# A change to a kernel

A Trainium2 kernel in raw Bass. Each change is traced through the code before it is run; then its result is given, and at the end why.

## The inputs

From the reference program:

~~~python
D_MODEL = 1024
BATCH = 1
SEQ = 1024
DEPTH = 1
MLA_HEADS = 8
MLA_NOPE = 64
MLA_ROPE = 32
MLA_V = 64
MLA_Q_RANK = 256
MLA_KV_RANK = 128
ROPE_THETA = 10000.0
DIFF_HEADS = 4
DIFF_HEAD_DIM = 64
DIFF_V = 2 * DIFF_HEAD_DIM
T5_BUCKETS = 32
T5_MAX_DIST = 128
N_EXPERTS = 32
TOP_K = 4
D_EXPERT = 1024
SWIGLU_LIMIT = 7.0
SWIGLU_ALPHA = 1.702
Q_BLOCK = 128
EXPERT_BLOCK = 128
NORM_EPS = 1e-5
NEG_INF = -1e30
OFF_KV = MLA_Q_RANK
OFF_DQ = OFF_KV + MLA_KV_RANK + MLA_ROPE
OFF_DK = OFF_DQ + DIFF_HEADS * 2 * DIFF_HEAD_DIM
OFF_DV = OFF_DK + DIFF_HEADS * 2 * DIFF_HEAD_DIM
OFF_GATE = OFF_DV + DIFF_HEADS * DIFF_V
IN_TOTAL = OFF_GATE + 2 * D_MODEL
IN_SPLITS = (OFF_KV, OFF_DQ, OFF_DK, OFF_DV, OFF_GATE)
kernel_name = "hybrid_mla_diffattn_t5_moe"
_drawn_inputs = setup_inputs
def setup_inputs(seed: int = 0) -> dict:
    key = jax.random.key(seed)
    ks = jax.random.split(key, 24)
    f32 = jnp.float32
    def nrm(k, shape, scale):
        return jax.random.normal(k, shape, f32) * scale
    mla_q_out = MLA_HEADS * (MLA_NOPE + MLA_ROPE)
    mla_kv_out = MLA_HEADS * (MLA_NOPE + MLA_V)
    x = jax.random.normal(ks[0], (BATCH, SEQ, D_MODEL), f32)
    offset = jax.random.randint(ks[1], (BATCH, 1), 0, 4096, dtype=jnp.int32)
    positions = (offset + jnp.arange(SEQ, dtype=jnp.int32)[None, :]).astype(jnp.int32)
    return {
        "x": x,
        "positions": positions,
        "norm_mix": 1.0 + nrm(ks[2], (DEPTH, D_MODEL), 0.02),
        "w_in": nrm(ks[3], (DEPTH, D_MODEL, IN_TOTAL), D_MODEL ** -0.5),
        "mla_q_norm": 1.0 + nrm(ks[4], (DEPTH, MLA_Q_RANK), 0.02),
        "w_q_b": nrm(ks[5], (DEPTH, MLA_Q_RANK, mla_q_out), MLA_Q_RANK ** -0.5),
        "mla_kv_norm": 1.0 + nrm(ks[6], (DEPTH, MLA_KV_RANK), 0.02),
        "w_kv_b": nrm(ks[7], (DEPTH, MLA_KV_RANK, mla_kv_out), MLA_KV_RANK ** -0.5),
        "diff_lambda": nrm(ks[8], (DEPTH, 4, DIFF_HEAD_DIM), 0.1),
        "diff_subln": 1.0 + nrm(ks[9], (DEPTH, DIFF_V), 0.02),
        "rel_bias": nrm(ks[10], (T5_BUCKETS, DIFF_HEADS), 0.5),
        "w_up_mla": nrm(ks[11], (DEPTH, MLA_HEADS * MLA_V, D_MODEL), (MLA_HEADS * MLA_V) ** -0.5),
        "w_up_diff": nrm(ks[12], (DEPTH, DIFF_HEADS * DIFF_V, D_MODEL), (DIFF_HEADS * DIFF_V) ** -0.5),
        "w_out": nrm(ks[13], (DEPTH, D_MODEL, D_MODEL), D_MODEL ** -0.5),
        "norm_ffn": 1.0 + nrm(ks[14], (DEPTH, D_MODEL), 0.02),
        "w_router": nrm(ks[15], (DEPTH, D_MODEL, N_EXPERTS), D_MODEL ** -0.5),
        "b_router": nrm(ks[16], (DEPTH, N_EXPERTS), 0.01),
        "w1": nrm(ks[17], (DEPTH, N_EXPERTS, D_MODEL, 2 * D_EXPERT), D_MODEL ** -0.5),
        "b1": nrm(ks[18], (DEPTH, N_EXPERTS, 2 * D_EXPERT), 0.02),
        "w2": nrm(ks[19], (DEPTH, N_EXPERTS, D_EXPERT, D_MODEL), D_EXPERT ** -0.5),
        "b2": nrm(ks[20], (DEPTH, N_EXPERTS, D_MODEL), 0.02),
        "norm_final": 1.0 + nrm(ks[21], (D_MODEL,), 0.02),
    }
def setup_inputs(seed=0):
    import zlib
    import numpy as np
    out = dict(_drawn_inputs(seed))
    spreads = {}
    factors = {'mla_q_norm': 4.626,
     'mla_kv_norm': 4.683,
     'b1': 16.43,
     'b2': 18.856,
     'norm_final': 20.755,
     'diff_subln': 16.491,
     'b_router': 3.928,
     'norm_ffn': 4.101}
    for name, (base, spread) in spreads.items():
        noise = np.random.default_rng([zlib.crc32(name.encode()), seed]).standard_normal(out[name].shape)
        drawn = base * np.exp(spread * noise) if base else spread * noise
        out[name] = __import__('jax').numpy.asarray(drawn.astype(out[name].dtype))
    for name, factor in factors.items():
        out[name] = (out[name] * factor).astype(out[name].dtype)
    return out
~~~

## The kernel

This version passes the check below. Parts that the changes do not touch are left out, as marked.

~~~python
from contextlib import ExitStack
import numpy as np
import concourse.bass as bass
from concourse import mybir
F32 = mybir.dt.float32
I32 = mybir.dt.int32
U32 = mybir.dt.uint32
ALU = mybir.AluOpType
ACT = mybir.ActivationFunctionType
AX = mybir.AxisListType.X
P = 128
SEQ = 1024
D = 1024
KT = D // P
TT = SEQ // P
HALF = 512
EPS = 1e-5
NEG = -1e30
MLA_HEADS, NOPE, ROPE, MLA_V = 8, 64, 32, 64
# ... lines 20 to 36 left out
JH = JOB // P
# ... lines 38 to 76 left out
def rope_rows():
    half = np.arange(0, ROPE, 2, dtype=np.float32) / np.float32(ROPE)
    f = np.tile(np.power(np.float32(10000.0), -half), 2 * P // ROPE)
# ... lines 80 to 95 left out
class Since:
    def __init__(self, sem, count):
        self.sem, self.count = sem, count
class Chain:
    def __init__(self, eng, sem, base=0):
        self.eng, self.sem, self.n = eng, sem, base
# ... lines 102 to 117 left out
    g.sem = lambda name: ctx.enter_context(nc.semaphore(name))
# ... lines 119 to 122 left out
    g.before = g.sb("before", [P, P])
# ... lines 124 to 159 left out
def bank(g, b, n=1):
    return g.banks[:, b * HALF:(b + n) * HALF]
DV_EARLY = 3
def stage_front(g, io):
# ... lines 164 to 174 left out
    projected, lat_out, lat_sq, lat_sum, lat_root, lat_done = (
        g.sem(n) for n in ("projected", "lat_out", "lat_sq", "lat_sum", "lat_root", "lat_done"))
    row_made, row_out, row_moved, row_flipped, bias_made, bias_masked = (
        g.sem(n) for n in ("row_made", "row_out", "row_moved", "row_flipped", "bias_made", "bias_masked"))
    g.row_made, g.row_out = row_made, row_out
    g.lat_sq, g.lat_out = lat_sq, lat_out
    value_made, value_out, angles, trig, steps = (
        g.sem(n) for n in ("value_made", "value_out", "angles", "trig", "latent_steps"))
# ... lines 183 to 200 left out
    with nc.Block() as block:
        @block.sync
        def _(sp):
# ... lines 204 to 207 left out
            half = ROPE // 2
            for to, col, n in ((0, OFF_KR, ROPE), (ROPE, OFF_KR + half, half), (ROPE + half, OFF_KR, half)):
# ... lines 210 to 332 left out
        def _(dve):
# ... lines 334 to 364 left out
            def argument(quarter, out):
                chain.step(nc.vector.tensor_scalar(turns_i, angle, 1.0 / turn, quarter, ALU.mult, ALU.add))
                chain.step(nc.vector.tensor_copy(turns, turns_i))
                src = angle
                for part in (part1, part2, part3):
                    chain.step(nc.vector.scalar_tensor_tensor(out=out, in0=turns, scalar=-float(part), in1=src, op0=ALU.mult, op1=ALU.add))
                    src = out
                chain.step(nc.vector.tensor_scalar(out, out, quarter * turn, limit, ALU.add, ALU.min))
# ... lines 373 to 375 left out
            for m in range(3):
# ... lines 377 to 381 left out
                if m == 1:
                    argument(0.25, arg_cos)
                    dve.sem_inc(angles, 1)
# ... lines 385 to 398 left out
            chain.step(nc.vector.tensor_tensor(kr, kr, rot, ALU.add))
# ... lines 400 to 435 left out
def move_pair_biases(g, io, pool):
# ... lines 437 to 441 left out
    with pool.Fori(0, TT) as i:
        for n in range(1 + DIFF_HEADS):
            pool.wait_ge(g.general_steps, GENERAL_STEPS * i + (3 + 2 + n * (1 + 2 * (BUCKETS - 1))))
            pool.sem_inc(g.carried, 1)
            pool.dma_start(io.pair_bias[n, bass.ds(i * P, P), :], v.acc if n else v.mask).then_inc(g.general_dma, 16)
            pool.wait_ge(g.general_dma, GENERAL_OUT * i + (GENERAL_IN + 16 * (n + 1)))
            pool.sem_inc(g.carried, 1)
def make_pair_biases(g, dve):
# ... lines 450 to 456 left out
    with dve.Fori(0, TT) as i:
# ... lines 458 to 461 left out
        for h in range(DIFF_HEADS):
            chain.step(nc.vector.tensor_scalar(v.acc, v.mask, v.rel[:, h:h + 1], None, ALU.add))
            for b, least in enumerate(thresholds()):
                col = b * DIFF_HEADS + h
                chain.step(nc.vector.tensor_scalar(v.tmp, v.dist, float(least), v.delta[:, col:col + 1], ALU.is_ge, ALU.mult))
                chain.step(nc.vector.tensor_tensor(v.acc, v.acc, v.tmp, ALU.add))
            dve.wait_ge(g.general_dma, GENERAL_OUT * i + (GENERAL_IN + 16 * (h + 2)))
PAIR_DMAS = 9
def load_pair(g, io, sp, hp):
# ... lines 471 to 473 left out
    half = ROPE // 2
    for k in range(2):
        for to, step, col, n in ((0, NOPE, 0, NOPE), (2 * NOPE, ROPE, NOPE, ROPE),
                                 (2 * NOPE + 2 * ROPE, ROPE, NOPE + half, half),
                                 (2 * NOPE + 2 * ROPE + half, ROPE, NOPE, half)):
# ... lines 479 to 486 left out
def side_plan():
    units = [(kind, 0, half) for kind, half in PAIR_UNITS]
    fill, done, ready, tile = [[] for u in range(MLA_STEPS)], [[] for u in range(MLA_STEPS)], [len(units)], DV_EARLY
    for p in range(MLA_HEADS // 2):
        base, spread = 2 * TT * p, ((0, 3), (1, 3), (2, 2)),
        for first in (0, 3) if p == MLA_HEADS // 2 - 1 else (0,):
            k = 0
            for r, count in spread:
                fill[base + first + r] = [(len(units), k + n) for n in range(count)]
                k += count
# ... lines 497 to 499 left out
        if p + 1 < MLA_HEADS // 2:
            for r, (kind, half) in enumerate(PAIR_UNITS):
                fill[base + TT + r] = [(len(units), n) for n in range(1 if kind == KEYS else 2)]
                done[base + TT + r].append(len(units))
                units.append((kind, p + 1, half))
            ready.append(len(units))
    return units, fill, done, ready
def stage_mla(g, io):
# ... lines 508 to 510 left out
        g.sem(n) for n in ("side_made", "side_taken", "q_rotated", "rot_steps"))
# ... lines 512 to 528 left out
    rotated = lambda n: sum(kind == ROTATE for kind, p, half in units[:n])
    unit_bank = lambda n: bank(g, (2, 3, 0, 1, 4, 5)[n] if n < len(PAIR_UNITS) else 7)
    with nc.Block() as block:
# ... lines 532 to 539 left out
        def _(pool):
            def bring_masks(general):
# ... lines 542 to 545 left out
                with pool.Fori(0, MLA_HEADS // 2) as hp:
                    for u in range(UNITS):
                        pool.wait_ge(scored, UNITS * hp + (u + 1))
                        pool.sem_inc(g.carried, 1)
                        pool.dma_start(mask[:, u % 2, :], io.pair_bias[0, (u % TT) * P:(u % TT + 1) * P, :]).then_inc(g.general_dma, 16)
                        pool.wait_ge(g.general_dma, MLA_MASKS_IN + 16 * (UNITS * hp + (u + 1)))
                        pool.sem_inc(g.carried, 1)
            either(g, pool, bring_masks)
        @block.tensor
        def _(pe):
            def attend(general):
# ... lines 557 to 560 left out
                def side(n, k):
                    kind, p, half = units[n]
                    if k == 0:
                        if n >= len(PAIR_UNITS):
                            wait_taken(n)
                        if kind == ROTATE and half == 0:
                            pe.wait_ge(w_pair, 16 * PAIR_DMAS * (p + 1))
                    cols = slice(half * HALF, (half + 1) * HALF)
# ... lines 569 to 615 left out
                for n, (kind, p, half) in enumerate(units[:len(PAIR_UNITS)]):
# ... lines 617 to 632 left out
        def _(dve):
# ... lines 634 to 638 left out
            def attend(general):
# ... lines 640 to 642 left out
                def side(n):
                    kind, p, half = units[n]
                    if kind != ROTATE:
                        return
                    cols = slice(half * HALF, (half + 1) * HALF)
# ... lines 648 to 651 left out
                    for j in range(2):
                        nc.vector.tensor_tensor(q_t[p % 2][j][NOPE:HEAD_QK, cols], rot[j * ROPE:(j + 1) * ROPE, 0, cols],
                                                rot[j * ROPE:(j + 1) * ROPE, 1, cols], ALU.add).then_inc(q_rotated, 1)
                def row_max(u):
# ... lines 656 to 658 left out
                    if general:
                        dve.wait_ge(g.general_dma, MLA_MASKS_IN + 16 * (u + 1))
                        nc.vector.tensor_tensor(s, s, mask[:, u % 2, :], ALU.add).then_inc(masked, 1)
                    else:
                        nc.vector.tensor_tensor(s[:, i * P:(i + 1) * P], s[:, i * P:(i + 1) * P], g.causal[:, :], ALU.add).then_inc(masked, 1)
# ... lines 664 to 694 left out
        def _(act):
            def attend(general):
                end, late_before = key_range(general)
                def side(n):
                    kind, p, half = units[n]
# ... lines 700 to 702 left out
                    if kind == VALUES:
                        nc.scalar.activation(at(g, V_DIFF + p * HALF, HALF), unit_bank(n), ACT.Copy).then_inc(side_taken, 1)
                        return
                    cols = slice(half * HALF, (half + 1) * HALF)
                    for j in range(2):
                        src = unit_bank(n)[j * NOPE:(j + 1) * NOPE]
                        if kind == PLAIN:
                            last = nc.scalar.activation(q_t[p % 2][j][0:NOPE, cols], src, ACT.Copy)
                        else:
                            last = nc.scalar.activation(k_t[p % 2][j][0:NOPE, cols], src, ACT.Copy, scale=MLA_SCALE)
# ... lines 713 to 718 left out
                def copy_early(u):
                    keys = min(HALF, (end(u % TT) + 1) * P)
                    act.wait_ge(turned0, u + 1)
                    nc.scalar.activation(prob_t[:, u % 2, 0:keys], bank(g, 4)[:, 0:keys], ACT.Copy).then_inc(pt_act, 1)
# ... lines 723 to 776 left out
def stage_diff(g, io):
# ... lines 778 to 788 left out
    first, second = slice(0, DIFF_DIM), slice(DIFF_DIM, P)
# ... lines 790 to 794 left out
    with nc.Block() as block:
# ... lines 796 to 802 left out
        def _(pool):
            def bring_biases(general):
# ... lines 805 to 807 left out
                with pool.Fori(0, DIFF_HEADS) as h:
                    for i in range(TT):
                        pool.wait_ge(scored, HALVES * h + (2 * i + 1))
                        pool.sem_inc(g.carried, 1)
                        pool.dma_start(pair_bias[:, i % 2, :].unsqueeze(1), io.pair_bias.rearrange("h (i p) k -> p h i k", p=P)[:, bass.ds(h + 1, 1), i, :]).then_inc(g.general_dma, 16)
                        pool.wait_ge(g.general_dma, DIFF_BIASES_IN + 16 * (TT * h + (i + 1)))
                        pool.sem_inc(g.carried, 1)
            either(g, pool, bring_biases)
        @block.tensor
        def _(pe):
            def attend(general):
# ... lines 819 to 830 left out
                def score(u, c):
# ... lines 832 to 836 left out
                    cols = slice(i * P, (i + 1) * P)
# ... lines 838 to 887 left out
        def _(dve):
# ... lines 889 to 895 left out
            nc.vector.tensor_scalar(g.lam[:, 5:6], g.lam[:, 4:5], -LAMBDA_INIT, None, ALU.add).then_inc(lam_steps, 1)
            dve.wait_ge(lam_steps, 3)
            nc.vector.tensor_copy(g.lam[:, 6:7], g.lam[:, 5:6]).then_inc(y_out, 2)
            def attend(general):
                end, late_before = key_range(general)
                ahead, fill, done = unit_plan(general)
                def low(n):
                    h, kind, c = unit_of(n, general)
                    cols, src = slice(c * HALF, (c + 1) * HALF), unit_bank(n, general)
# ... lines 905 to 914 left out
                def row_max(u):
                    h, i = divmod(u, TT)
                    keys, near = (end(i) + 1) * P, 0 if general else max(0, i - 1) * P
                    for c in range(2):
# ... lines 919 to 921 left out
                        if general:
                            dve.wait_ge(g.general_dma, DIFF_BIASES_IN + 16 * (u + 1))
                            nc.vector.tensor_tensor(sc, sc, pair_bias[:, i % 2, :], ALU.add).then_inc(biased, 1)
                        else:
                            nc.vector.tensor_tensor(sc[:, near:keys], sc[:, near:keys],
                                                    bias_t[:, h, 2 * P - (keys - near):2 * P], ALU.add).then_inc(biased, 1)
                        dve.wait_ge(biased, s + 1)
                        nc.vector.reduce_max(neg_max[:, s % HALVES:s % HALVES + 1], sc[:, 0:keys], AX, negate=True).then_inc(max_known, 1)
                def combine(u):
# ... lines 931 to 938 left out
                    nc.vector.scalar_tensor_tensor(out=prob[:, s, 0:keys], in0=prob[:, s + 1, 0:keys], scalar=share[:, i:i + 1],
                                                   in1=prob[:, s, 0:keys], op0=ALU.mult, op1=ALU.add).then_inc(combined, 1)
# ... lines 941 to 971 left out
        def _(act):
            nc.scalar.activation(g.lam[:, 2:4], g.lam[:, 0:2], ACT.Exp).then_inc(lam_steps, 1)
            def attend(general):
                end, late_before = key_range(general)
                ahead, fill, done = unit_plan(general)
                def high(n):
                    h, kind, c = unit_of(n, general)
                    cols, src = slice(c * HALF, (c + 1) * HALF), unit_bank(n, general)
                    act.wait_ge(projected, n + 1)
                    if kind == KEY:
                        k0, k1 = k_c[h % 2]
                        for out, rows in ((k0[first, cols], first), (k0[second, cols], first), (k1[second, cols], second), (k1[first, cols], second)):
                            last = nc.scalar.activation(out, src[rows], ACT.Copy)
                    else:
                        for c0, rows in ((0, first), (1, second)):
                            last = nc.scalar.activation(q_c[c0][rows, cols], src[rows], ACT.Copy, scale=DIFF_SCALE)
# ... lines 988 to 1002 left out
                def copy_early(u):
                    keys = min(HALF, (end(u % TT) + 1) * P)
                    act.wait_ge(turned0, u + 1)
                    nc.scalar.activation(prob_t[:, u % 2, 0:keys], bank(g, 4)[:, 0:keys], ACT.Copy).then_inc(pt_act, 1)
# ... lines 1007 to 1027 left out
def stage_merge(g, io):
# ... lines 1029 to 1044 left out
    with nc.Block() as block:
# ... lines 1046 to 1059 left out
        def _(pe):
# ... lines 1061 to 1072 left out
            pe.sem_inc(made, 2)
            with pe.Fori(0, KT // 2) as i:
                for s in range(2):
                    pe.wait_ge(w_tile[s], 64 * i + 64)
                    halves = [slice(h * HALF, (h + 1) * HALF) for h in range(2)]
# ... lines 1078 to 1093 left out
        def _(act):
            act.wait_ge(sub_steps, GAIN)
            nc.scalar.activation(g.ssq[:, :], g.ssq[:, :], ACT.Sqrt, scale=1.0 / DIFF_V, bias=g.eps[:, 0:1]).then_inc(sub_steps, 1)
            for n in range(0, 16, 2):
                act.wait_ge(turned, n + 1)
                if n < 8:
                    last = nc.scalar.activation(yt[:, n // 2, 0:HALF], bank(g, n % 8), ACT.Copy)
                else:
                    last = nc.scalar.activation(yt[:, n // 2, 0:HALF], bank(g, n % 8), ACT.Copy, scale=g.gain_sub[:, 1:2])
                last.then_inc(copied_a, 1)
            for k in range(KT):
                nc.scalar.activation(h_hi[:, k, :], ht[:, k, :], ACT.Copy).then_inc(h_hi_ready, 1)
            def high(s, rounds):
                act.wait_ge(w_tile[s], 64 * rounds + 64)
                nc.scalar.activation(w_parts[:, s, 0], at(g, W_MERGE + 3072 * s, 2 * SEQ).rearrange("p (b k n) -> p b k n", b=2, k=KT),
                                     ACT.Copy).then_inc(w_hi_ready, 1)
# ... lines 1110 to 1123 left out
        def _(dve):
            dve.sem_inc(merged, 2)
# ... lines 1126 to 1130 left out
            for rows in (slice(0, 16), slice(16, 32)):
# ... lines 1132 to 1148 left out
            def merge(i, last):
                for s in range(2):
                    if not (last and s == 1):
                        low(2 * i + s + 1, 1 - s)
                    for h in range(2):
# ... lines 1154 to 1158 left out
                        nc.vector.tensor_tensor(out[:, bass.ds(2 * i + s, 1), h * HALF:(h + 1) * HALF], gate[:, 2 * h, :],
                                                gate[:, 2 * h + 1, :], ALU.add).then_inc(merged, 1)
# ... lines 1161 to 1181 left out
def stage_out(g, io):
# ... lines 1183 to 1219 left out
    before, perm = at(g, ORDER + 256, JOBS)[0:JOBS], at(g, ORDER + 320, JOBS)[0:JOBS]
    rank_of, key_of = at(g, ORDER + 384, 1)[0:JOBS], at(g, ORDER + 400, 1)[0:JOBS]
    code_of = at(g, ORDER + 448, P)[0:JOBS]
    with nc.Block() as block:
# ... lines 1224 to 1285 left out
        def _(pe):
# ... lines 1287 to 1344 left out
            for t in range(TT):
# ... lines 1346 to 1352 left out
                if t == 6:
                    pe.wait_ge(keyed.sem, keyed.count + 1)
                    nc.tensor.transpose(bank(g, 3)[0:JOBS, 0:P], key, g.ident[:, :])
                    nc.tensor.transpose(bank(g, 3)[0:JOBS, P:2 * P], code, g.ident[:, :]).then_inc(counted, 1)
            pe.wait_ge(keyed.sem, keyed.count + 2)
            nc.tensor.matmul(bank(g, 0)[:, 0:JOBS], code_of, perm, start=True, stop=True).then_inc(counted, 1)
        @block.scalar
        def _(act):
# ... lines 1361 to 1376 left out
            nc.scalar.activation(gates_t, bank(g, 2, 2)[0:EXPERTS], ACT.Copy).then_inc(gates_out, 1)
            for t in range(TT):
                act.wait_ge(bias_made, t + 1)
                nc.scalar.activation(x2[:, t, :], bank(g, 4 + 2 * (t % 2), 2), ACT.Copy).then_inc(based, 1)
        @block.vector
        def _(dve):
            chain = g.chain = Chain(dve, chain_s)
            def add(t):
# ... lines 1385 to 1390 left out
                nc.vector.tensor_tensor(x2[:, t, :], bank(g, 2 * s, 2), x[:, s, :], ALU.add).then_inc(added, 1)
# ... lines 1392 to 1399 left out
            def choose(t):
                dve.wait_ge(scored, t + 1)
                nc.vector.tensor_tensor(logits[:, t, :], bank(g, 6)[:, 0:EXPERTS], b_r, ALU.add).then_inc(biased, 1)
# ... lines 1403 to 1407 left out
            def member_of(t):
                ranks = slice(t * TOP_K, (t + 1) * TOP_K)
# ... lines 1410 to 1416 left out
                nc.vector.tensor_tensor(earlier[:, t + 1, :], earlier[:, t, :], member[:, t, :], ALU.add).then_inc(ranked, 1)
                dve.wait_ge(ranked, t + 1)
            def gates_of(t):
                ranks = slice(t * TOP_K, (t + 1) * TOP_K)
# ... lines 1421 to 1427 left out
            def place_of(t):
                ranks = slice(t * TOP_K, (t + 1) * TOP_K)
                dve.wait_ge(placed, t + 1)
                chain.step(nc.vector.tensor_tensor(place[:, t, :], bank(g, 7)[:, t * EXPERTS:(t + 1) * EXPERTS], start_row, ALU.add))
# ... lines 1432 to 1438 left out
            for rows in (slice(EXPERTS, 2 * EXPERTS), slice(2 * EXPERTS, P)):
                chain.step(nc.vector.memset(at(g, B_IN + 2 * D_EXP, D)[rows], 0.0))
            dve.wait_ge(router_in, 32)
            add(0)
            for t in range(TT):
                norm(t)
                if t + 1 < TT:
                    add(t + 1)
# ... lines 1447 to 1463 left out
            for j in range(2, LIST // JOB):
                chain.step(nc.vector.scalar_tensor_tensor(out=more, in0=cnt, scalar=float(JOB * j), in1=more, op0=ALU.is_gt, op1=ALU.add))
            chain.step(nc.vector.tensor_tensor(tri2, v.tri, more.unsqueeze(1).broadcast_to([P, EXPERTS, EXPERTS]), ALU.mult))
            chain.step(nc.vector.reduce_sum(upto, tri2, AX))
            chain.step(nc.vector.tensor_scalar(g.total[:, 0:1], upto[:, EXPERTS - 1:EXPERTS], float(EXPERTS), None, ALU.add))
            chain.step(nc.vector.tensor_copy(job_e, v.job_no))
            chain.step(nc.vector.tensor_copy(job_id[:, 0:EXPERTS], v.expert_row))
            chain.step(nc.vector.tensor_scalar(job_id[:, EXPERTS:JOBS], job_e, float(EXPERTS), None, ALU.add))
# ... lines 1472 to 1477 left out
            chain.step(nc.vector.tensor_scalar(job_d, job_d, 1.0, None, ALU.add))
# ... lines 1479 to 1481 left out
            chain.step(nc.vector.scalar_tensor_tensor(out=job_d, in0=job_e, scalar=float(LIST // JOB), in1=job_d, op0=ALU.mult, op1=ALU.add))
# ... lines 1483 to 1490 left out
            chain.step(nc.vector.scalar_tensor_tensor(out=job_n, in0=job_w, scalar=-float(JOB), in1=job_n, op0=ALU.mult, op1=ALU.add))
# ... lines 1492 to 1496 left out
            chain.step(nc.vector.tensor_scalar(key[:, 0:1], key[:, 0:1], float(64 * 2 * SEQ), None, ALU.add))
            nc.vector.scalar_tensor_tensor(out=code, in0=place_f, scalar=float(CODE), in1=code, op0=ALU.mult, op1=ALU.add).then_inc(keyed.sem, 1)
            dve.wait_ge(keyed.sem, keyed.count + 1)
# ... lines 1500 to 1502 left out
            chain.step(nc.vector.tensor_scalar(b1_t[:, :, FT:], src[:, :, FT:], 1.0, None, ALU.add))
# ... lines 1504 to 1511 left out
            chain.step(nc.vector.tensor_scalar(g.job_place[:, 0:JOBS], code, 1.0 / CODE, -0.5 * MOST / CODE, ALU.mult, ALU.add))
            chain.step(nc.vector.tensor_scalar(g.job_expert[:, 0:JOBS], code, 1.0 / (CODE * LIST // JOB),
                                               -0.5 * (1 - 1.0 * (CODE - MOST) * JOB / (CODE * LIST)), ALU.mult, ALU.add))
            chain.step(nc.vector.tensor_copy(place_f, g.job_place[:, 0:JOBS]))
            chain.step(nc.vector.scalar_tensor_tensor(out=g.job_count[:, 0:JOBS], in0=place_f, scalar=-float(CODE), in1=code, op0=ALU.mult, op1=ALU.add))
# ... lines 1517 to 1547 left out
def stage_experts(g, io):
# ... lines 1549 to 1554 left out
    y_made, yg_dve, yg_act = (g.sem("moe_" + n) for n in ("y_made", "yg_dve", "yg_act"))
    act_hi_ready, act_lo_ready, w_hi_ready, w_lo_ready, piece_used = (
        g.sem("moe_" + n) for n in ("act_hi_ready", "act_lo_ready", "w_hi_ready", "w_lo_ready", "piece_used"))
    low_out, joined = Since(g.lat_sq, 6), Since(g.lat_out, 3)
    w1, w2 = weight_slots(g)
    xg, yg = tiled(g, XG, JH, D), tiled(g, YG, JH, D)
    xt, act_t = tiled(g, XT, KT, JOB), tiled(g, ACT_T, FT, JOB)
    glu, sig, lin = (tiled(g, EG + n * HALF, 2, JOB) for n in range(3))
    low_sums, low_added = at(g, EG, D)[0:P // 2], Since(g.row_made, 3)
# ... lines 1564 to 1577 left out
    weight = lambda n, h: g.entries[:, bass.ds(2 * JH * n + (2 * h + 1), 1)]
# ... lines 1579 to 1581 left out
    with nc.Block() as block:
# ... lines 1583 to 1612 left out
        def _(pool):
# ... lines 1614 to 1616 left out
            def find_rows(n, seen):
                nc.gpsimd.tensor_copy(rows_in, ent.bitcast(I32)[:, bass.ds(n, 1), :, 0]).then_inc(rows_known, 1)
                pool.wait_ge(rows_known, seen)
                pool.sem_inc(g.carried, 1)
            def scatter(halves):
                for h in range(JH):
                    rows = P if h < halves else FEW
                    pool.indirect_dma_start(out=io.acc, out_offset=bass.IndirectOffsetOnAxis(ap=rows_out[0:rows, h:h + 1], axis=0),
                                            in_=yg[0:rows, h, :], in_offset=None, compute_op=ALU.add,
                                            bounds_check=ROWS - 1, oob_is_err=True).then_inc(scattered, 16)
            def by_halves(n, step):
                count = pool.value_load(g.job_count[0:1, bass.ds(n, 1)], min_val=0, max_val=SEQ)
                with pool.If(count > P):
                    step(2)
                with pool.Else():
                    step(1)
            pool.sem_inc(yg_free, 1)
            load_entries(1)
            pool.wait_ge(g.acc_out, 16 * TT)
            for t in range(TT):
                pool.indirect_dma_start(out=io.acc, out_offset=bass.IndirectOffsetOnAxis(ap=g.row_ids[:, t:t + 1], axis=0),
                                        in_=x2[:, t, :], in_offset=None, compute_op=ALU.add,
                                        bounds_check=ROWS - 1, oob_is_err=True).then_inc(scattered, 16)
            pool.wait_ge(scattered, 16 * TT)
            total = pool.value_load(g.total[0:1, 0:1], min_val=EXPERTS, max_val=JOBS)
            with pool.Fori(0, JOBS) as n:
                with pool.If(total > n):
                    pool.wait_ge(ent_in, 16 * n + 32)
                    pool.wait_ge(x_turned, 4 * n + 4)
# ... lines 1646 to 1652 stand in the diff
                    pool.sem_inc(g.carried, 1)
                    by_halves(n, scatter)
                    pool.wait_ge(scattered, 32 * n + (16 * TT + 32))
                    pool.sem_inc(yg_free, 1)
                with pool.Else():
                    pool.nop()
            pool.wait_ge(ent_in, 16 * total + 32)
        @block.tensor
        def _(pe):
            def turn_x(halves):
                for k in range(KT):
                    for h in range(halves):
                        last = nc.tensor.transpose(bank(g, 4 + k // 2)[:, (k % 2) * JOB + h * P:(k % 2) * JOB + (h + 1) * P],
# ... lines 1666 to 1671 stand in the diff
                        last = nc.tensor.matmul(bank(g, 2 * (c % 2) + s)[:, a * JOB:a * JOB + P], w1[c][:, s, k, a * P:(a + 1) * P],
                                                xt[:, k, 0:P], start=(k == 0), stop=(k == KT - 1))
                last.then_inc(made, 1)
            def first_wide(n, c, s, rows):
# ... lines 1676 to 1681 stand in the diff
                        last = nc.tensor.matmul(sums[:, 0, :], first_part[p][:, 1, k, :], x_hi[:, k, :], start=False, stop=(k == KT - 1),
                                                skip_group_check=rows < JOB or k == KT - 1)
                    if a == 0:
                        last.then_inc(slot_used.sem, 1)
                last.then_inc(made, 1)
            def turn_next(n, next_count):
                pe.wait_ge(gathered, 32 * n + 64)
                with pe.If(next_count > P):
                    turn_x(2)
                with pe.Else():
                    turn_x(1)
            def job(n, wide, count, next_count):
                pe.wait_ge(xt_dve, 2 * n + 2)
                pe.wait_ge(xt_act, 4 * n + 4)
                for c in range(4):
                    pe.wait_ge(g.w_in[c], 32 * n + 32)
                    if c >= 2:
                        pe.wait_ge(act_ready, 4 * n + (c - 1))
# ... lines 1700 to 1710 stand in the diff
                            first_wide(n, c, s, MID)
                if not wide:
                    turn_next(n, next_count)
                halves = 2 if wide else 1
                if wide:
                    pe.sem_inc(piece_used, 2)
                pe.wait_ge(act_lo_ready, 4 * n + 3)
                for c in range(2):
                    for q in range(4 * c, 4 * c + 4):
                        pe.wait_ge(w_lo_ready, 8 * n + (q + 1))
                        if q == 3:
                            pe.wait_ge(act_lo_ready, 4 * n + 4)
                            if wide:
                                turn_next(n, next_count)
# ... lines 1725 to 1730 left out
                        for h in range(halves):
# ... lines 1732 to 1734 left out
                            else:
                                with pe.If(count > MID):
# ... lines 1737 to 1747 left out
            with nc.Fori(0, JOBS, engines=[mybir.EngineType.PE], hint_back_edge=True) as n:
                with pe.If(total > n):
                    count = pe.value_load(g.job_count[0:1, bass.ds(n, 1)], min_val=0, max_val=SEQ)
                    next_count = pe.value_load(g.job_count[0:1, bass.ds(n + 1, 1)], min_val=0, max_val=SEQ)
                    with pe.If(count < P + 1):
                        job(n, False, count, next_count)
                    with pe.Else():
                        job(n, True, count, next_count)
                with pe.Else():
                    pe.nop()
        def first_free(eng, n, p):
            if p % 2 == 0:
                eng.wait_ge(slot_used.sem, USES * n + (slot_used.count + p // 2 + 1))
            else:
                eng.wait_ge(made, 8 * n + (p + 1) // 2)
        def second_free(eng, n, q):
            if q % 4 < 3:
                eng.wait_ge(slot_used.sem, USES * n + (slot_used.count + W1_PIECES // 2 + 3 * (q // 4) + q % 4 + 1))
# ... lines 1766 to 1768 left out
        def _(act):
            def take_x(n, wide):
                if wide:
                    for k in range(KT):
                        if k % 2 == 0:
                            act.wait_ge(x_turned, 4 * n + (k // 2 + 1))
                        last = nc.scalar.activation(x_hi[:, k, :], bank(g, 4 + k // 2)[:, (k % 2) * JOB:(k % 2 + 1) * JOB], ACT.Copy,
# ... lines 1776 to 1779 left out
                for k in range(KT // 2, KT):
                    if k % 2 == 0:
                        act.wait_ge(x_turned, 4 * n + k // 2 + 1)
                    nc.scalar.activation(xt[:, k, 0:P], bank(g, 4 + k // 2)[:, (k % 2) * JOB:(k % 2) * JOB + P], ACT.Copy,
                                         scale=g.gain_ffn[:, k:k + 1]).then_inc(xt_act, 1)
            def high(n, q, wide):
# ... lines 1786 to 1791 left out
                if not wide and q >= 6:
                    act.wait_ge(piece_used, 2 * n + (q - 5))
                nc.scalar.activation(second_part(q, wide)[:, 0], piece_of(q), ACT.Copy).then_inc(w_hi_ready, 1)
            def first_high(n, p):
                if p % 4 == 0:
                    act.wait_ge(g.w_in[p // 4], 32 * n + 32)
                if p >= 4:
                    first_free(act, n, p - 4)
                nc.scalar.activation(first_part[p][:, 0], first_of(p), ACT.Copy).then_inc(v_hi_ready.sem, 1)
            def job(n, wide, count, next_count):
                def split(i):
                    if i < W1_PIECES:
                        first_high(n, i)
                    else:
                        high(n, i - W1_PIECES, True)
# ... lines 1807 to 1815 stand in the diff
                for c in range(4):
                    if wide:
                        split(4 * c + 4)
# ... lines 1819 to 1824 stand in the diff
                        take_low(c, 1)
                        split(4 * c + 7)
                    act.wait_ge(act_ready, 4 * n + (c + 1))
                    nc.scalar.activation(act_hi[:, 2 * c:2 * c + 2, 0:w], act_t[:, 2 * c:2 * c + 2, 0:w], ACT.Copy).then_inc(act_hi_ready, 1)
                    if not wide and c < 3:
                        high(n, 2 * c, False)
                        high(n, 2 * c + 1, False)
                if wide:
                    for q in range(4, 6):
                        high(n, q, wide)
                    with act.If(next_count > P):
                        take_x(n + 1, True)
                    with act.Else():
                        take_x(n + 1, False)
                else:
                    take_x(n + 1, False)
                for q in range(6, 8):
                    high(n, q, wide)
                def next_high():
                    with act.If(next_count > P):
                        for p in range(3):
                            second_free(act, n, p + 4)
                            first_high(n + 1, p)
                    with act.Else():
                        act.nop()
                def whole(halves):
                    act.wait_ge(yg_free, n + 1)
                    for h in range(halves):
                        act.wait_ge(y_made, 4 * n + (3 + h if wide else 4))
                        nc.scalar.activation(yg[:, h, HALF:], bank(g, 2 + h), ACT.Copy, scale=weight(n, h)).then_inc(yg_act, 1 if wide else 2)
                if not wide:
# ... lines 1856 to 1866 stand in the diff
                    nc.scalar.activation(low_sums[:, HALF:], bank(g, 3)[P // 2:P], ACT.Copy).then_inc(yg_act, 1)
            act.sem_inc(yg_act, 2)
            first_high(0, 0)
            take_x(0, True)
            for p in range(1, 3):
                first_high(0, p)
            total = act.value_load(g.total[0:1, 0:1], min_val=EXPERTS, max_val=JOBS)
            with act.Fori(0, JOBS) as n:
                with act.If(total > n):
                    count = act.value_load(g.job_count[0:1, bass.ds(n, 1)], min_val=0, max_val=SEQ)
                    next_count = act.value_load(g.job_count[0:1, bass.ds(n + 1, 1)], min_val=0, max_val=SEQ)
                    with act.If(count > P):
                        job(n, True, count, next_count)
                    with act.Else():
                        job(n, False, count, next_count)
# ... lines 1882 to 1890 left out
        def _(dve):
# ... lines 1892 to 1907 left out
                part = second_part(q, wide)
                nc.vector.tensor_tensor(part[:, 1], piece_of(q), part[:, 0], ALU.subtract).then_inc(w_lo_ready, 1)
            def first_low(n, p):
                dve.wait_ge(v_hi_ready.sem, W1_PIECES * n + (v_hi_ready.count + p + 1))
                nc.vector.tensor_tensor(first_part[p][:, 1], first_of(p), first_part[p][:, 0], ALU.subtract).then_inc(v_lo_ready.sem, 1)
            def job(n, wide, count, next_count, expert):
                def split(i):
                    if i < W1_PIECES:
                        first_low(n, i)
                    else:
                        low(n, i - W1_PIECES, True)
                w = JOB if wide else P
                if wide:
                    first_low(n, 3)
                else:
# ... lines 1923 to 1929 stand in the diff
                    last.then_inc(joined.sem, 1)
                    dve.wait_ge(joined.sem, 8 * n + (joined.count + 2 * c + s + 1))
                    nc.vector.tensor_scalar(dst, dst, limit, None, ALU.min).then_inc(ready, 2)
                def plain(c, s):
                    dst, ready, limit = ((glu, g_ready, LIMIT), (lin, l_ready, LIMIT + 1.0))[s]
                    dve.wait_ge(made, 8 * n + 2 * c + s + 1)
                    for a in range(2):
                        nc.vector.tensor_scalar(dst[:, a, 0:w], bank(g, 2 * (c % 2) + s)[:, a * JOB:a * JOB + w],
                                                b1_t[:, bass.ds(expert, 1), s * FT + 2 * c + a], limit, ALU.add, ALU.min).then_inc(ready, 1)
                for c in range(4):
                    if wide:
                        split(4 * c + 4)
                        join(c, 0)
                        split(4 * c + 5)
# ... lines 1944 to 1958 left out
                    fs = slice(2 * c, 2 * c + 2)
# ... lines 1960 to 1962 left out
                    if wide:
                        with dve.If(count > MID):
                            low_act(act_lo[:, fs, 0:JOB], slice(0, JOB)).then_inc(act_lo_ready, 1)
                        with dve.Else():
                            low_act(act_lo[:, fs, 0:P], slice(0, P))
                            low_act(act_hi[:, fs, MID:JOB], slice(P, MID)).then_inc(act_lo_ready, 1)
                    else:
                        low_act(act_lo[:, fs, 0:P], slice(0, P)).then_inc(act_lo_ready, 1)
# ... lines 1971 to 1977 left out
                        take_x(n + 1, True)
                    with dve.Else():
                        take_x(n + 1, False)
                else:
                    take_x(n + 1, False)
                for q in range(6, 8):
                    low(n, q, wide)
                def next_low():
                    with dve.If(next_count > P):
                        for p in range(3):
                            first_low(n + 1, p)
                    with dve.Else():
                        dve.nop()
                def whole(halves):
# ... lines 1992 to 1998 stand in the diff
                        dve.sem_inc(low_added.sem, 2)
# ... lines 2000 to 2020 stand in the diff
                first_low(0, p)
            total = dve.value_load(g.total[0:1, 0:1], min_val=EXPERTS, max_val=JOBS)
            with dve.Fori(0, JOBS) as n:
                with dve.If(total > n):
                    expert = dve.value_load(g.job_expert[0:1, bass.ds(n, 1)], min_val=0, max_val=EXPERTS - 1)
                    count = dve.value_load(g.job_count[0:1, bass.ds(n, 1)], min_val=0, max_val=SEQ)
                    next_count = dve.value_load(g.job_count[0:1, bass.ds(n + 1, 1)], min_val=0, max_val=SEQ)
                    with dve.If(count > P):
                        job(n, True, count, next_count, expert)
                    with dve.Else():
                        job(n, False, count, next_count, expert)
                with dve.Else():
                    dve.nop()
            dve.wait_ge(end.gain_in, 16)
# ... lines 2035 to 2089 left out
~~~

## The check

Each version is built for the chip and then run in the instruction-level simulator with its race detector on. The run must end, and the outputs must be finite and agree with the reference within bounds. A version can fail by a data race, a semaphore race, a deadlock, NaN or inf, wrong values, a read of memory that it has not written, or a refusal by the build. The simulator fills memory that was never written with NaN and refuses most reads of bytes that still belong to an earlier tile.

## Change 1, to the kernel above

~~~diff
--- before.py
+++ after.py
@@ -1646,7 +1646,7 @@
                     find_rows(n + 1, 2 * n + 2)
                     by_halves(n + 1, lambda halves: gather_rows(g, io, pool, halves))
                     load_entries(n + 2)
-                    pool.wait_ge(yg_dve, 2 * n + 4)
+                    pool.wait_ge(yg_dve, 3 * n + 6)
                     pool.wait_ge(yg_act, 2 * n + 4)
                     nc.gpsimd.tensor_copy(rows_out, ent.bitcast(I32)[:, bass.ds(n, 1), :, 0]).then_inc(rows_known, 1)
                     pool.wait_ge(rows_known, 2 * n + 3)
@@ -1666,6 +1666,13 @@
                                                    xg[:, h, k * P:(k + 1) * P], g.ident[:, :])
                     if k % 2 == 1:
                         last.then_inc(x_turned, 1)
+            def bank_free(n, b):
+                if b < 2:
+                    pe.wait_ge(yg_dve, 3 * n + (b + 1))
+                else:
+                    pe.wait_ge(yg_act, 2 * n + (b - 1))
+                if b == 3:
+                    pe.wait_ge(yg_dve, 3 * n + 3)
             def first_narrow(n, c, s):
                 for a in range(2):
                     for k in range(KT):
@@ -1676,6 +1683,8 @@
                 for a in range(2):
                     p = 4 * c + 2 * s + a
                     pe.wait_ge(v_lo_ready.sem, W1_PIECES * n + (v_lo_ready.count + p + 1))
+                    if c == 0:
+                        bank_free(n, 2 * s + a)
                     sums = wide_sums(c, s, a)
                     for k in range(KT):
                         nc.tensor.matmul(sums[:, :, 0:rows], first_part[p][:, 0, k, :], x_both[:, :, k, 0:rows], start=(k == 0), stop=(k == KT - 1))
@@ -1700,11 +1709,9 @@
                     for s in range(2):
                         if not wide:
                             if c < 2:
-                                pe.wait_ge((yg_dve, yg_act)[c], 2 * n + (s + 1))
+                                bank_free(n, 2 * c + s)
                             first_narrow(n, c, s)
                             continue
-                        if c == 0:
-                            pe.wait_ge((yg_dve, yg_act)[s], 2 * n + 2)
                         with pe.If(count > MID):
                             first_wide(n, c, s, JOB)
                         with pe.Else():
@@ -1807,9 +1814,9 @@
                 w = JOB if wide else P
                 if wide:
                     first_high(n, 3)
-                else:
-                    act.sem_inc(low_out.sem, 8)
                 def take_low(c, s):
+                    if c == 0 and s == 0:
+                        act.wait_ge(yg_dve, 3 * n + 3)
                     act.wait_ge(made, 8 * n + 2 * c + s + 1)
                     b = 4 * (c % 2) + 2 * s
                     nc.scalar.activation((glu, lin)[s], bank(g, b, 2).rearrange("p (a y t) -> p a y t", a=2, y=2)[:, :, 1, :], ACT.Copy).then_inc(low_out.sem, 1)
@@ -1819,6 +1826,8 @@
                         take_low(c, 0)
                         split(4 * c + 5)
                     act.wait_ge(g_ready, 8 * n + 2 * c + 2)
+                    if not wide and c == 0:
+                        act.sem_inc(low_out.sem, 9)
                     nc.scalar.activation(sig[:, :, 0:w], glu[:, :, 0:w], ACT.Sigmoid, scale=ALPHA).then_inc(s_ready, 1)
                     if wide:
                         split(4 * c + 6)
@@ -1856,11 +1865,12 @@
                     whole(1)
                     return
                 with act.If(count > MID):
+                    act.sem_inc(low_out.sem, 1)
                     next_high()
                     whole(2)
                 with act.Else():
                     act.wait_ge(y_made, 4 * n + 2)
-                    nc.scalar.activation(low_sums[:, 0:HALF], bank(g, 1)[P // 2:P], ACT.Copy)
+                    nc.scalar.activation(low_sums[:, 0:HALF], bank(g, 1)[P // 2:P], ACT.Copy).then_inc(low_out.sem, 1)
                     next_high()
                     whole(1)
                     act.wait_ge(y_made, 4 * n + 4)
@@ -1923,7 +1933,7 @@
                     dve.sem_inc(joined.sem, 8)
                 def join(c, s):
                     dst, ready, limit = ((glu, g_ready, LIMIT), (lin, l_ready, LIMIT + 1.0))[s]
-                    dve.wait_ge(low_out.sem, 8 * n + (low_out.count + 2 * c + s + 1))
+                    dve.wait_ge(low_out.sem, 9 * n + (low_out.count + 2 * c + s + 1))
                     for a in range(2):
                         last = nc.vector.scalar_tensor_tensor(out=dst[:, a, :], in0=wide_sums(c, s, a)[:, 0, :], scalar=b1_t[:, bass.ds(expert, 1), s * FT + 2 * c + a],
                                                               in1=dst[:, a, :], op0=ALU.add, op1=ALU.add)
@@ -1992,7 +2002,7 @@
                     dve.wait_ge(yg_free, n + 1)
                     for h in range(halves):
                         dve.wait_ge(y_made, 4 * n + (1 + h if wide else 2))
-                        nc.vector.tensor_scalar(yg[:, h, 0:HALF], bank(g, h), weight(n, h), None, ALU.mult).then_inc(yg_dve, 1 if wide else 2)
+                        nc.vector.tensor_scalar(yg[:, h, 0:HALF], bank(g, h), weight(n, h), None, ALU.mult).then_inc(yg_dve, h + 1 if wide else 3)
                 if wide:
                     with dve.If(count > MID):
                         whole(2)
@@ -2000,21 +2010,24 @@
                         next_low()
                     with dve.Else():
                         whole(1)
+                        upper = slice(0, P // 2)
+                        def add_low(c):
+                            half = low_sums[:, c * HALF:(c + 1) * HALF]
+                            return nc.vector.tensor_tensor(half, half, bank(g, 1 + 2 * c)[upper], ALU.add)
+                        dve.wait_ge(low_out.sem, 9 * n + (low_out.count + 9))
+                        add_low(0).then_inc(yg_dve, 1)
                         next_low()
                         dve.wait_ge(yg_act, 2 * n + 4)
-                        upper = slice(0, P // 2)
-                        for c in range(2):
-                            last = nc.vector.tensor_tensor(low_sums[:, c * HALF:(c + 1) * HALF], low_sums[:, c * HALF:(c + 1) * HALF],
-                                                           bank(g, 1 + 2 * c)[upper], ALU.add)
-                        last.then_inc(low_added.sem, 1)
+                        add_low(1).then_inc(low_added.sem, 1)
+                        dve.wait_ge(yg_dve, 3 * n + 5)
                         dve.wait_ge(low_added.sem, 2 * n + (low_added.count + 1))
                         nc.vector.tensor_scalar(yg[upper, 1, :], low_sums, weight(n, 1)[upper], None, ALU.mult).then_inc(yg_dve, 1)
-                        dve.wait_ge(yg_dve, 2 * n + 4)
+                        dve.wait_ge(yg_dve, 3 * n + 6)
                         dve.sem_inc(low_added.sem, 1)
                 else:
                     whole(1)
                     dve.sem_inc(low_added.sem, 2)
-            dve.sem_inc(yg_dve, 2)
+            dve.sem_inc(yg_dve, 3)
             first_low(0, 0)
             take_x(0, True)
             for p in range(1, 3):
~~~

### Trace

1. The hunks in order.
 - Pool: the `yg_dve` wait before the scatter goes from `2n+4` to `3n+6`.
 - PE: new `bank_free(n, b)` over `yg_dve` and `yg_act`, for banks 0 to 3.
 - `first_wide`: for c=0, `bank_free(n, 2*s+a)` before each sum.
 - PE `job`: narrow uses `bank_free(n, 2*c+s)`; the wide waits at `2n+2` go.
 - ACT: the narrow `low_out` increment of 8 goes; `take_low(0,0)` gains a wait on `yg_dve` at `3n+3`.
 - ACT: narrow `sem_inc(low_out.sem, 9)` after the first `g_ready` wait.
 - ACT tail: `low_out` +1 in both wide branches.
 - DVE `join`: stride 9. `whole`: increments of `h+1`, or 3 if narrow.
 - DVE mid branch: `low_sums` is added in two pieces, the first before `next_low()`. The seed of `yg_dve` becomes 3.

2. Counts of `yg_dve`. The seed is 3, so job n starts at 3n+3. Wide above MID: +1 (h=0), +2 (h=1), ending at 3n+6. Wide up to MID: `whole(1)` +1, `add_low(0)` +1, final `tensor_scalar` +1, ending at 3n+6. Narrow: +3. For n=0 each path goes from 3 to 6, and for n=5 from 18 to 21. The pool wait `3 * n + 6` therefore means the whole job in every path. `yg_act` is unchanged: seed 2, two per job.

3. Which previous read frees each bank? Take job 4 after job 3; `yg_dve` moves from 12 to 15 in job 3. Bank 0 waits for 13: the h=0 read of bank 0 in either wide path, or the end of narrow. Bank 1 waits for 14: above MID the count jumps from 13 to 15 after the bank 1 read; in the mid path 14 is `add_low(0)`, which reads bank 1. Bank 2 waits for `yg_act` 9, ACT's h=0 read of bank 2. Bank 3 waits for `yg_act` 10 and `yg_dve` 15, covering ACT's read and `add_low(1)`. For n=0 the seeds 3 and 2 satisfy all four.

4. Does bank 1's count also cover ACT's read of `bank(g, 1)[P // 2:P]`? That copy now carries `.then_inc(low_out.sem, 1)`, and DVE waits for `9 * n + (low_out.count + 9)` before `add_low(0)`. PE, seeing 3n+5 of the old job, is behind both readers. The increment sits on the engine instruction, so it marks completion.

5. Do the bank numbers match the writes? For wide, `take_low` uses `b = 4 * (c % 2) + 2 * s` with two banks by a, so c=0 writes banks 2s+a: 0, 1, 2, 3. For narrow, `2 * (c % 2) + s` gives 0, 1 at c=0 and 2, 3 at c=1, equal to `2 * c + s`. The definition of `wide_sums` is left out; its layout is fixed by `take_low`.

6. Counts of `low_out`. The base is 6. A wide job gives eight `take_low` increments plus one in either tail branch: 9. Narrow gives 9. In job 2, `join(0,0)` waits for 18+6+1=25 and `join(3,1)` for 32; the mid wait is 33. Job 3 starts from 33. These agree.

7. Can another increment meet the mid wait? It asks for 9n+15. If job n+1 is narrow, ACT's `sem_inc(..., 9)` could run on the sequencer while the copy is in flight. It follows `act.wait_ge(g_ready, 8 * n + 2 * c + 2)`, which for job n+1 is met only by that job's `plain(0, 0)`, after DVE has left the mid branch. If job n+1 is wide, its first `take_low` follows the wait on `yg_dve` at 3(n+1)+3 = 3n+6, again past DVE's wait. Could the ninth increment of job n stand in for `take_low(3,1)` in `join(3,1)`? ACT first waits for `act_ready` at 4n+4, which depends on `lin` from that join. That closes it.

8. `low_sums` is `at(g, EG, D)`, columns 0 to 1023 from EG, while `glu` is 0 to 511, `sig` 512 to 1023 and `lin` from 1024. The removed PE wait used to hold off everything following `made`. Now `made` 8n+1 requires only banks 0 and 1, and in the mid path PE can get there before `add_low(1)` and the final read. Can ACT overwrite `glu` early? The added `act.wait_ge(yg_dve, 3 * n + 3)` is satisfied only by the final `tensor_scalar`, so no. `sig` comes later behind `g_ready`; `lin` does not overlap. In a narrow job DVE writes `glu` after its own wait for 3n+6 of the old job.

9. The split addition on DVE. `add_low(0)` reads the columns ACT wrote (`low_out`) and bank 1; PE's data in bank 1 is covered because ACT waited for `y_made` 4n+2. `add_low(1)` follows `yg_act` 2n+4, behind ACT's `y_made` 4n+4. The final `tensor_scalar` reads both halves. The Trainium skill's VectorE page says back-to-back program order alone does not make a same-engine read after write safe; here waits on `yg_dve` 3n+5 and `low_added` stand before it. 3n+5 is exactly the count after `add_low(0)`. `low_added` still grows by 2 per job.

10. PSUM conflicts. The Trainium skill's PSUM page makes any two engines on one bank and quadrant at once an error. In the mid path DVE reads bank 0 while ACT reads bank 1, then DVE reads bank 1 after ACT; ACT reads 2 and 3, then DVE reads 3. PE's next writes are held by step 3. For c=1, wide banks 4 to 7 do not depend on the removed waits; c=2 reuse rests on waits not changed.

11. Deadlock? DVE in the mid path waits for ACT's copy, which waits for `y_made` 4n+2. PE needs `w_lo_ready` up to q=7, and DVE issued `low(n, 6)` and `low(n, 7)` before `whole`. `next_low()` needs ACT's `next_high()`, issued after the copy and fed by PE's current job. ACT's new wait for 3n+3 needs `yg_act` and `low_out`, both already issued by ACT, and `yg_free` from the pool for an older job. PE in `first_wide` takes `v_lo_ready` first, then the bank; neither awaits the blocked PE job. No cycle forms.

12. Operands. The new accesses are `tensor_tensor` on partitions 0 to 63, with one PSUM input, legal for VectorE. No space is added. Unprinted lines near 1882 or after 2034 could use `yg_dve`; nothing printed shows a stale count.

13. Every changed count balances on all three paths. The riskiest new access is ACT's `take_low(0,0)` write into `glu` over `low_sums`, closed by `act.wait_ge(yg_dve, 3 * n + 3)`. The nearest semaphore risk, the narrow increment of 9, is closed by the `g_ready` wait in front of it. The forecast is a pass.

Verdict before the run: it passes the check (chance of passing: 87 in 100).

### Result

The version passed the check. It also gave the right result on a Trainium2 chip.

## Why change 1 passed

A near version failed with a semaphore race:

~~~text
SemaphoreRace: Activation (I-15097) increments semaphore 141:lat_sq from 114 to 123 and is not ordered after DVE (I-15688)'s wait for it >= 114, which can be met by Activation (I-15063) (incremented it to 114) and also by this update: on hardware the wait may pass after either.
~~~

From that version to this one:

~~~diff
--- before.py
+++ after.py
@@ -1815,6 +1815,4 @@
                 if wide:
                     first_high(n, 3)
-                else:
-                    act.sem_inc(low_out.sem, 9)
                 def take_low(c, s):
                     if c == 0 and s == 0:
@@ -1829,4 +1827,6 @@
                         split(4 * c + 5)
                     act.wait_ge(g_ready, 8 * n + 2 * c + 2)
+                    if not wide and c == 0:
+                        act.sem_inc(low_out.sem, 9)
                     nc.scalar.activation(sig[:, :, 0:w], glu[:, :, 0:w], ACT.Sigmoid, scale=ALPHA).then_inc(s_ready, 1)
                     if wide:
@@ -2007,5 +2007,5 @@
                     with dve.If(count > MID):
                         whole(2)
-                        dve.sem_inc(low_added.sem, 1)
+                        dve.sem_inc(low_added.sem, 2)
                         next_low()
                     with dve.Else():
@@ -2021,10 +2021,11 @@
                         add_low(1).then_inc(low_added.sem, 1)
                         dve.wait_ge(yg_dve, 3 * n + 5)
-                        dve.wait_ge(low_added.sem, n + (low_added.count + 1))
+                        dve.wait_ge(low_added.sem, 2 * n + (low_added.count + 1))
                         nc.vector.tensor_scalar(yg[upper, 1, :], low_sums, weight(n, 1)[upper], None, ALU.mult).then_inc(yg_dve, 1)
                         dve.wait_ge(yg_dve, 3 * n + 6)
+                        dve.sem_inc(low_added.sem, 1)
                 else:
                     whole(1)
-                    dve.sem_inc(low_added.sem, 1)
+                    dve.sem_inc(low_added.sem, 2)
             dve.sem_inc(yg_dve, 3)
             first_low(0, 0)
~~~

The easiest place to break is `low_out`, the semaphore `lat_sq`, with base 6. In a job wider than P but not above MID, DVE waits for `9 * n + (low_out.count + 9)` before `add_low(0)`, meaning ACT's ninth increment of that job: the `low_sums[:, 0:HALF]` copy. A following narrow job must add its 9 from ACT's queue, where nothing but a wait holds it behind DVE.

The near version ran `act.sem_inc(low_out.sem, 9)` at the start of the narrow job. Its message fits exactly: 9·11 + 15 = 114, and no `join` wait, at 9n + 7 to 9n + 14, can ask for 114, so the wait is job 11's. ACT's move from 114 to 123 is job 12's narrow increment, not ordered after that wait. The rule: an increment that a `>=` wait did not count, but by which that wait can also be met, must be ordered after that wait or after the increments the wait counted; the message shows this one ordered after neither.

Here the increment stands after `act.wait_ge(g_ready, 8 * n + 2 * c + 2)` with c = 0. Only DVE's `plain(0, 0)` of the same job brings that value, and DVE issues it after the previous job's `low_out` wait. A wide successor is held by `act.wait_ge(yg_dve, 3 * n + 3)` before its first `take_low`.

The near version also differs in the `low_added` stride and increments; its message names neither.

The trace in hindsight. The forecast was right. Step 7 decided it: it asked whether another increment could meet the 9n+15 wait, and closed the narrow case with `g_ready` and the wide case with `yg_dve` 3n+6. The near version's 114 to 123 is that very race at n = 11. Steps 2, 6 and 8 recount correctly. Step 5 rested on the left-out `wide_sums`, and step 12 left unseen uses of `yg_dve` open. The pass found no fault in any of these in the simulated run, and the chip run gave the right result.

To carry over. When a skipped path tops up a shared semaphore in one bulk increment, check that the increment follows a wait which only the consumer's progress past its last wait of the previous iteration can meet, or that it is ordered after the increments which that last wait counted.
